# A change to a kernel

A Trainium2 kernel in raw Bass. Each change is traced through the code before it is run; then its result is given, and at the end why.

## The inputs

From the reference program:

~~~python
D_MODEL = 1024
BATCH = 1
SEQ = 512
DEPTH = 1
GDN_HEADS = 8
GDN_HEAD_DIM = 128
GDN_WIDTH = GDN_HEADS * GDN_HEAD_DIM
GDN_CHUNK = 64
CONV_K = 5
DIL_GROUPS = ((128, 1), (512, 4), (2048, 16))
DIL_N_GROUPS = 3
DIL_HEADS_PER_GROUP = 4
DIL_HEADS = DIL_N_GROUPS * DIL_HEADS_PER_GROUP
DIL_HEAD_DIM = 128
DIL_WIDTH = DIL_HEADS * DIL_HEAD_DIM
DIL_OUT_WIDTH = DIL_HEADS_PER_GROUP * DIL_HEAD_DIM
DIL_BLOCK = 64
REL_BUCKETS = 32
REL_MAX_DIST = 1024
D_FF = 4 * D_MODEL
EPS = 1e-6
NEG = -1e30
C_QA = 0
C_KA = C_QA + GDN_WIDTH
C_VA = C_KA + GDN_WIDTH
C_ZA = C_VA + GDN_WIDTH
C_AF = C_ZA + GDN_WIDTH
C_AB = C_AF + GDN_HEADS
C_BF = C_AB + GDN_HEADS
C_BB = C_BF + GDN_HEADS
C_QB = C_BB + GDN_HEADS
C_KB = C_QB + DIL_WIDTH
C_VB = C_KB + DIL_WIDTH
C_GA = C_VB + DIL_WIDTH
C_GB = C_GA + D_MODEL
IN_COLS = C_GB + D_MODEL
GRID_W = 64
HEAD_DIM = 64
RWKV_HEADS = 8
RWKV_WIDTH = RWKV_HEADS * HEAD_DIM
DECAY_RANK = 64
ICLR_RANK = 64
GATE_RANK = 128
NA_HEADS = 8
N_GROUPS = 4
def setup_inputs(seed=0):
    out = dict(first_inputs(seed))
    for name, value in second_inputs(seed + 1).items():
        if name != "x":
            out[name + "_2"] = value
    return out
def setup_inputs(seed=0):
    import zlib
    import numpy as np
    out = dict(_drawn_inputs(seed))
    spreads = {}
    factors = {'norm1_g_2': 5.305,
     'w_up_f_2': 3.574,
     'w_up_b_2': 3.596,
     'k_a_2': 2.777,
     'lnx_g_2': 64.0,
     'lnx_b_2': 64.0,
     'q_gain_2': 25.886,
     'k_gain_2': 27.119,
     'rpb_2': 31.662,
     'b_gate_2': 25.955,
     'norm2_g_2': 11.932,
     'b_router_group_2': 64.0,
     'b_router_expert_2': 28.2,
     'k_k_2': 7.341}
    for name, (base, spread) in spreads.items():
        noise = np.random.default_rng([zlib.crc32(name.encode()), seed]).standard_normal(out[name].shape)
        drawn = base * np.exp(spread * noise) if base else spread * noise
        out[name] = __import__('jax').numpy.asarray(drawn.astype(out[name].dtype))
    for name, factor in factors.items():
        out[name] = (out[name] * factor).astype(out[name].dtype)
    return out
~~~

## The kernel

This version passes the check below. Parts that the changes do not touch are left out, as marked.

~~~python
import math
from contextlib import ExitStack, contextmanager
from collections import namedtuple
import numpy as np
import concourse.bass as bass
from concourse import mybir
F32 = mybir.dt.float32
F32R = mybir.dt.float32r
ALU = mybir.AluOpType
ACT = mybir.ActivationFunctionType
AX = mybir.AxisListType.X
U32 = mybir.dt.uint32
ds = bass.ds
P = 128
T = 512
NT = T // P
D = 1024
# ... lines 18 to 30 left out
LINES, LINE = 9, 2 * P - 1
# ... lines 32 to 35 left out
NAROW, NAR = 64, 8
NEXP, NGRP, DE = 32, 4, 256
# ... lines 38 to 105 left out
    def link(self, ins):
        self.n += 1
        ins.then_inc(self.sem, 1)
        self.eng.wait_ge(self.sem, self.n)
# ... lines 110 to 113 left out
class Phase:
# ... lines 115 to 127 left out
    def sb(self, name, shape, dt=F32):
        return self.ctx.enter_context(self.nc.sbuf_tensor(f"{self.name}_{name}", shape, dt))
    def banks(self, n=8):
        return [self.ctx.enter_context(self.nc.psum_tensor(f"{self.name}_bank{i}", [P, 512], F32)) for i in range(n)]
# ... lines 132 to 140 left out
def norm_phase(nc, G, name, gain, first=None, gains=None, parts=None, early=()):
    with Phase(nc, name, "gain_in const_in set_ x_ready xsq xroot h_ready turned parted early_in chain") as ph:
# ... lines 143 to 148 left out
        bank = ph.banks()
        block = ph.block()
        done = 1 if gains is not None else 0
        own = lnw[:, 1 if gains is not None else 0]
# ... lines 153 to 168 left out
        def _(act):
            def squares(t):
                if first is not None:
                    act.wait_ge(x_in[t], 16)
                elif t >= 2:
                    act.wait_ge(s.x_ready, t - 1)
                act.activation(h[:, t, :], G.X[:, t, :], ACT.Square, accum_out=ss[:, 3, t:t + 1]).then_inc(s.xsq, 1)
                act.wait_ge(s.xsq, t + 1 - done)
                if first is not None:
                    act.wait_ge(s.set_, 4)
                act.activation(ss[:, 4, t:t + 1], ss[:, 3, t:t + 1], ACT.Sqrt, bias=G.eps[:, 0:1], scale=1.0 / D).then_inc(s.xroot, 1)
            def take(t):
                for half in range(2):
                    act.wait_ge(s.turned, 2 * t + half + 1)
                    dst = (G.hT[:] if parts is None else parts[0][:])[:, 4 * half:4 * half + 4, t * P:(t + 1) * P]
# ... lines 184 to 248 left out
    for half in range(2):
# ... lines 250 to 253 left out
def attention_phase(nc, G, w_in, rel_bias, hot, band, lines_dram, early):
    W9, CH = 9, 10
    with Phase(nc, "att", "small line_mm lines_ready lines_out toep h_h h_l hi lo proj copied logits logits_taken "
# ... lines 257 to 267 left out
        Y = G.Y[:].rearrange("p t d -> p (t d)")
        wr = Y[:, 0:2 * D].rearrange("p (b k c) -> p b k c", b=2, k=KT)
        PT = Y[:, 2 * D:2 * D + 12 * P].rearrange("p (b c) -> p b c", b=2)
        st = ph.sb("st", [P, SIG, 4])
        bank = ph.banks()
        block = ph.block()
        LW = LINE + 1
# ... lines 275 to 303 left out
        def _(pool):
            for r in range(DHG * W9):
# ... lines 306 to 315 left out
                if 5 <= r < 5 + DHG:
# ... lines 317 to 319 left out
                    src = bass.AP(tensor=lines_dram.tensor, offset=lines_dram.offset + h * LINES * LW,
# ... lines 321 to 323 left out
        def _(pe):
            def chunk(i, c):
# ... lines 326 to 328 left out
                dst = bank[g % 2]
# ... lines 330 to 343 left out
            def logits(a, tail=False):
                i, rho, b = a // SIG, a % SIG, a // SIG % 2
                pe.wait_ge(s.copied, i * CH + (CH if tail else 6))
                if a:
                    pe.wait_ge(s.logits_taken, a - 1 if tail and rho else a)
                b0, b1 = logits_banks(a, tail)
                pe.matmul(b0[:, :], q[b][:, 0, rho, :], k_[b][:, 0, :, :], start=True, stop=True)
                pe.matmul(b1[:, 0:P], q[b][:, 1, rho, :], k_[b][:, 1, rho, :], start=True, stop=True)
                pe.matmul(b1[:, P:2 * P], q[b][:, 2, rho, :], k_[b][:, 2, rho, :], start=True, stop=True).then_inc(s.logits, 1)
            def turn(a):
                pe.wait_ge(s.p_ready, a + 1)
                if a:
                    pe.wait_ge(s.pt_ready, a)
                for j in range(6):
                    ins = pe.transpose(bank[4 + j // 4][:, (j % 4) * P:(j % 4 + 1) * P], L[:, a % SIG, j * P:(j + 1) * P], G.c("ident"))
                ins.then_inc(s.turned, 1)
# ... lines 360 to 398 left out
        def _(act):
# ... lines 400 to 411 left out
            def copy(i, c):
# ... lines 413 to 416 left out
                src = bank[g % 2]
# ... lines 418 to 428 left out
            def turn(a):
                act.wait_ge(s.turned, a + 1)
                if a >= 2:
                    act.wait_ge(s.out, a - 1)
                act.activation(PT[:, a % 2, 0:512], bank[4][:, :], ACT.Copy)
                act.activation(PT[:, a % 2, 512:768], bank[5][:, 0:256], ACT.Copy).then_inc(s.pt_ready, 1)
# ... lines 435 to 519 left out
def products(pe, bank, left, right, pairs, start=True, stop=True):
    for n, (l, r) in enumerate(pairs):
        pe.matmul(bank, left(0, l), right(0, r), start=(start and n == 0), stop=False)
        pe.matmul(bank, left(0, l), right(1, r), start=False, stop=False)
        ins = pe.matmul(bank, left(1, l), right(0, r), start=False, stop=(stop and n == len(pairs) - 1))
# ... lines 525 to 530 left out
def gdn_phase(nc, G, w_in, dt_row, alog_row, convw, norm_col, hh, hl, gc_dram, nt_dram, inv_dram, early, gate_cols, gates_dram, logits_back):
    with Phase(nc, "gdn", "small h_h h_l ab abs_ sc1 sc2 sc3 gd cum cums expd gt turned gts gc_out gcb hi lo proj conv sq vs zs "
# ... lines 533 to 546 left out
        rn = ph.sb("rn", [P, 2, T])
        qT = ph.sb("qT", [P, T])
        kT = ph.sb("kT", [P, 2, T])
# ... lines 550 to 567 left out
        bank = ph.banks()
        block = ph.block()
        xr, yr, hr = (a.rearrange("p a b -> p (a b)") for a in (G.X[:], G.Y[:], G.hT[:]))
        TW = xr.rearrange("p (b m n c) -> p b m n c", b=2, m=4, n=NT)
# ... lines 572 to 580 left out
        raw = [first[0], first[1]] + [wr[:, r % 2] for r in range(2, nblocks)]
# ... lines 582 to 616 left out
        def _(sp):
# ... lines 618 to 627 left out
            def decay_rows(h):
# ... lines 629 to 631 left out
                src = bass.AP(tensor=gc_dram.tensor, offset=gc_dram.offset + h * 16 * P, ap=[[0, P], [1, 16 * P]])
# ... lines 633 to 642 left out
            for p in periods:
# ... lines 644 to 648 left out
                if h is not None:
# ... lines 650 to 652 left out
                    for b in range(NBLK):
                        c0 = slice(b * HB, (b + 1) * HB)
                        src = NTm[c0, h % 2].rearrange("p d n c -> p (d n) c")
# ... lines 656 to 668 left out
                if h is not None:
# ... lines 670 to 679 left out
                    for b in range(NBLK):
                        c0 = slice(b * HB, (b + 1) * HB)
                        dst = TW[c0, h % 2].rearrange("p m n c -> p (m n) c")
# ... lines 683 to 706 left out
        def _(pool):
# ... lines 708 to 712 left out
            def solve(h, between=None):
                pool.wait_ge(s.nt_out, 128 * (h + 1))
                pool.tensor_tensor(NTm[:, h % 2, 0], NTm[:, h % 2, 0], NTm[:, h % 2, 1], ALU.add).then_inc(s.nadd, 1)
                X = XX[:, 0]
# ... lines 717 to 786 left out
        def _(pe):
# ... lines 788 to 792 left out
            def fill(n):
                for _ in range(n):
                    if not todo:
                        return
                    r, k = todo.pop(0)
                    if k == 0:
                        pe.wait_ge(s.lo, r + 1)
                        if r >= 2:
                            pe.wait_ge(*emptied(r - 2))
                    if r == 0:
                        pe.wait_ge(s.h_l, k + 1)
                    ins = products(pe, bank[r % 2][:, :], lambda part, k: ws[:, r % 2, part, k, :], lambda part, k: (hh, hl)[part][:, k, :],
                                   [(k, k)], start=(k == 0), stop=(k == KT - 1))
                    if k == KT - 1:
                        ins.then_inc(s.proj, 1)
# ... lines 808 to 827 left out
            def squares(h):
                pe.wait_ge(s.sq, 2 * h + 1)
                if h == 0:
                    pe.wait_ge(s.gts, 1)
                elif h >= 2:
                    pe.wait_ge(s.r, 6 * (h - 1))
                    pe.wait_ge(s.vn, 8 * (h - 1))
                pe.matmul(bank[4][:, :], G.c("ones"), sq[:, 0, :], start=True, stop=True).then_inc(s.ssq, 1)
                pe.wait_ge(s.sq, 2 * h + 2)
                pe.matmul(bank[5][:, :], G.c("ones"), sq[:, 1, :], start=True, stop=True).then_inc(s.ssq, 1)
# ... lines 838 to 1100 left out
        def _(dve):
# ... lines 1102 to 1132 left out
            def take_yz(i, l):
                A, C, B, N = (TW[:, i % 2, m] for m in (AN, CT, BT, CN))
# ... lines 1135 to 1262 left out
def merge_from_logits(nc, G, name, w_a, w_b, gate_view, w_out, parts, gates_dram, wg, wa, sg, wb_room, out_room, gate_bias=None):
    ka, kb = w_a.shape[0] // P, w_b.shape[0] // P
    last = KT - 1
    with Phase(nc, name, "o_h o_l gate_h first_l second_l gate_in bias_in a_h a_l b_h b_l gate_mm a_mm b_mm sig part mixed next_in") as ph:
# ... lines 1267 to 1274 left out
        bank = ph.banks()
# ... lines 1276 to 1355 left out
        def _(act):
# ... lines 1357 to 1361 left out
            def high_b(q):
# ... lines 1363 to 1365 left out
                act.activation(wbs[:, q % 2, 0], wb[:, q % 2], ACT.Copy).then_inc(s.b_h, 1)
            def split(k):
                act.activation(oh[:, k, :], branch[k], ACT.Copy).then_inc(s.o_h, 1)
# ... lines 1369 to 1385 left out
            act.activation(wgs[:, 0, 0], wg[0], ACT.Copy).then_inc(s.gate_h, 1)
# ... lines 1387 to 1390 left out
            act.activation(wgs[:, 1, 0], wg[1], ACT.Copy).then_inc(s.gate_h, 1)
# ... lines 1392 to 1421 left out
def out_phase(nc, G, name, w_out, rows, gain, ms, out_room, branch_gain=None, parts=None, first_up=None, rows_dram=None, router=None):
    with Phase(nc, name, "w_h w_l m_h m_l done bsq mean broot gain_in x_ready xsq xroot h_ready turned parted up_in up_h up_l "
# ... lines 1424 to 1429 left out
        bank = ph.banks()
# ... lines 1431 to 1472 left out
        def _(pe):
# ... lines 1474 to 1477 left out
            def turn(t):
                pe.wait_ge(s.h_ready, t + 1)
                turn_rows(pe, bank[2 * t:2 * t + 2], h[:, t, :], G.c("ident"), s.turned)
            def route(t):
                if router is not None:
# ... lines 1483 to 1487 left out
                    ins.then_inc(s.logits, 1)
# ... lines 1489 to 1511 left out
        def _(act):
# ... lines 1513 to 1522 left out
            def squares(t):
                act.wait_ge(s.x_ready, t + 1)
                act.activation(h[:, t, :], G.X[:, t, :], ACT.Square, accum_out=ss[:, 3, t:t + 1]).then_inc(s.xsq, 1)
                act.wait_ge(s.xsq, t + 1)
                act.activation(ss[:, 4, t:t + 1], ss[:, 3, t:t + 1], ACT.Sqrt, bias=G.eps[:, 0:1], scale=1.0 / D).then_inc(s.xroot, 1)
            def take(t):
                for half in range(2):
                    act.wait_ge(s.turned, 2 * t + half + 1)
                    dst = (G.hT[:] if parts is None else parts[0][:])[:, 4 * half:4 * half + 4, t * P:(t + 1) * P]
                    act.activation(dst, four(bank[2 * t + half]), ACT.Copy).then_inc(s.parted, 1)
            for k in range(KT):
                act.wait_ge(w_ready[k % 4], 16 * (k // 4) + 16)
                act.activation(ws[:, k, 0], wr[:, out_room[k % 4], :], ACT.Copy).then_inc(s.w_h, 1)
                act.activation(ms[:, k, 0], G.mT[:, k, :], ACT.Copy).then_inc(s.m_h, 1)
# ... lines 1537 to 1544 left out
            else:
# ... lines 1546 to 1553 left out
                act.activation(ms[:, :, 0, 0:DE], first_up[0][:], ACT.Copy).then_inc(s.up_h, 1)
# ... lines 1555 to 1573 left out
        def _(dve):
# ... lines 1575 to 1578 left out
            def residual(t):
                if branch_gain is not None:
# ... lines 1581 to 1583 left out
                    for half in range(2):
                        c0 = slice(half * 512, (half + 1) * 512)
# ... lines 1586 to 1590 left out
                else:
                    dve.wait_ge(x_in[t], 16)
                    for half in range(2):
                        c0 = slice(half * 512, (half + 1) * 512)
# ... lines 1595 to 1602 left out
            def take(t):
                for half in range(2):
                    cols = slice(4 * half, 4 * half + 4), slice(t * P, (t + 1) * P)
                    dve.wait_ge(s.parted, 2 * t + half + 1)
                    dve.tensor_tensor(parts[1][:, cols[0], cols[1]], four(bank[2 * t + half]), parts[0][:, cols[0], cols[1]], ALU.subtract)
            def logits(t):
                if t == 0:
                    dve.wait_ge(s.route_in, 32)
                dve.wait_ge(s.logits, t + 1)
                dve.tensor_tensor(lg[:, t, :], bank[2 * t][:, 0:NGRP + NEXP], brt[:], ALU.add)
# ... lines 1613 to 1615 left out
            if branch_gain is None:
# ... lines 1617 to 1620 left out
                for t in range(2, NT):
                    residual(t)
                    normed(t)
                    if router is not None:
                        logits(t - 2)
                if router is not None:
                    logits(2)
                    logits(3)
# ... lines 1629 to 1645 left out
def ffn_phase(nc, G, groups, view_up, view_down, hh, hl, wu, wus0, gains, gain_rows):
    with Phase(nc, "ff", "up_in down_in up_h up_l down_h down_l up relu square he_h he_l down added gain_in "
# ... lines 1648 to 1653 left out
        bank = ph.banks()
# ... lines 1655 to 1725 left out
        def _(act):
            act.sem_inc(s.relu, 4)
            def high_up(i, j):
# ... lines 1729 to 1732 left out
                act.activation(wus[j][0], wu[:], ACT.Copy).then_inc(s.up_h, 1)
            def high_down(i, j):
# ... lines 1735 to 1737 left out
                act.activation(wds[:, j, 0], wd[:], ACT.Copy).then_inc(s.down_h, 1)
            def units(i, j):
# ... lines 1740 to 1752 left out
                act.activation(hes[:, j, 0], he, ACT.Copy).then_inc(s.he_h, 1)
# ... lines 1754 to 1826 left out
def router_phase(nc, G, lg, rows, expert, place, weight, weights):
    NR, PAD, ROUND = NGRP + NEXP, 16, 8388608.0
    with Phase(nc, "rt", "dif e1 e2 picked counted sel listed chain") as ph:
# ... lines 1830 to 1846 left out
        bank = ph.banks(3)
# ... lines 1848 to 1873 left out
        def _(dve):
# ... lines 1875 to 1910 left out
            for m in range(5):
                src, dst, at = sums[:, m % 2], sums[:, 1 - m % 2], PAD - (1 << m)
                c.link(dve.tensor_tensor(dst[:, PAD:PAD + NEXP], src[:, PAD:PAD + NEXP], src[:, at:at + NEXP], ALU.add))
# ... lines 1914 to 1967 left out
def moe_phase(nc, G, weights, rows, expert, rows_dram, y_dram):
    with Phase(nc, "moe", "turned hg_in act_s hid turned2 heT gu down y0 y1") as ph:
# ... lines 1970 to 1972 left out
        bank = ph.banks()
# ... lines 1974 to 2024 left out
        def _(pe):
            def turn(q):
                j = q % 2
                pe.wait_ge(h_in[j], q // 2 * 16 + 16)
                for half in range(2):
                    if q or half:
                        pe.wait_ge(s.act_s, q * 2 + half - 1)
                    for k in range(4):
                        kk = 4 * half + k
                        ins = pe.transpose(bank[half][:, k * P:(k + 1) * P], hg[:, j].rearrange("p (c k) -> p k c", k=KT)[:, kk], G.c("ident"))
                    ins.then_inc(s.turned, 1)
            def gate_up(q):
# ... lines 2037 to 2044 left out
                for k in range(KT):
                    for e in range(2):
                        half = slice(e * HALF, (e + 1) * HALF)
# ... lines 2048 to 2057 left out
            def down(q):
# ... lines 2059 to 2062 left out
                for half in range(2):
                    if q:
                        pe.wait_ge(s.y0 if half == 0 else s.y1, q)
                    for f in range(2):
                        for e in range(2):
                            r = slice(e * HALF, (e + 1) * HALF)
# ... lines 2069 to 2071 left out
            turn(0)
            gate_up(0)
            turn(1)
            for q in range(PAIRS):
# ... lines 2076 to 2078 left out
                if q + 2 < PAIRS:
                    turn(q + 2)
                down(q)
        @block.scalar
        def _(act):
            def rows_in(q):
                j = q % 2
                for half in range(2):
# ... lines 2087 to 2089 left out
                    act.activation(hgT[:, j, 4 * half:4 * half + 4, :], four(bank[half]), ACT.Copy).then_inc(s.act_s, 1)
# ... lines 2091 to 2096 left out
            def take(q):
# ... lines 2098 to 2101 left out
                act.activation(yo[:, j, 0:512], bank[5][:, :], ACT.Copy).then_inc(s.y0, 1)
# ... lines 2103 to 2171 left out
def grid_attention_phase(nc, G, w_in, rpb, gains, hh, hl, x_dram, early):
    PAIR, UNITS = 4, 8
    with Phase(nc, "na", "toep small hi lo proj copied sqd ssq lnd rn qk vtr vtok masked logits taken negmax expd "
               "p_ready turned pt out out_taken bias_ready spill early_in chain achain") as ph:
        s = ph.s
        w_ready = ph.sems("w_ready", 2)
        toep = ph.sems("toep", PAIR)
        ws = ph.sb("ws", [P, 2, 2, KT, P], F32R)
        bias = ph.sb("bias", [P, 8, 14, 64])
        gn = ph.sb("gn", [P, 2])
# ... lines 2182 to 2191 stand in the diff
        Y = G.Y[:].rearrange("p t d -> p (t d)")
        wr = Y[:, 0:2048].rearrange("p (b k c) -> p b k c", b=2, k=KT)
        L = Y[:, 2048:4096].rearrange("p (r c) -> p r c", r=4)
# ... lines 2195 to 2200 stand in the diff
                if r < 2:
                    sp.sem_inc(w_ready[r], 16)
                elif r < last:
                    sp.wait_ge(s.lo, r - 1)
                    c0 = cols[r % 3] + r // 3 * P
                    sp.dma_start(wr[:, r % 2], wv[:, :, c0:c0 + P]).then_inc(w_ready[r % 2], 16)
            def rows(i):
                for h in (2 * i, 2 * i + 1):
                    for half in range(2):
                        src = bass.AP(tensor=rpb.tensor, offset=rpb.offset + (h * 15 + 1 - half) * 127, ap=[[1, 64], [127, 14], [1, 64]])
                        sp.dma_start(bias[64 * half:64 * half + 64, h], src).then_inc(toep[i], 16)
            load(0)
            load(1)
            sp.dma_start(gn[:], gains).then_inc(s.small, 16)
# ... lines 2215 to 2220 left out
            for dst, view in early:
                sp.dma_start(dst, view).then_inc(s.early_in, 16)
# ... lines 2223 to 2230 left out
        def _(pe):
            todo = []
            def fill(n):
                for _ in range(n):
                    if not todo:
                        return
                    i, b, k = todo.pop(0)
                    r = 3 * i + b
                    if k == 0:
                        pe.wait_ge(s.lo, r + 1)
                        if b == 0 and i:
                            pe.wait_ge(s.vtok, i)
                        elif b == 1 and i:
                            pe.wait_ge(s.lnd, 2 * i)
                        elif b == 2:
                            pe.wait_ge(s.lnd, 2 * i + 1)
                    ins = products(pe, bank[b % 2][:, :], lambda part, k: ws[:, r % 2, part, k, :], lambda part, k: (hh, hl)[part][:, k, :],
                                   [(k, k)], start=(k == 0), stop=(k == KT - 1))
                    if k == KT - 1:
                        ins.then_inc(s.proj, 1)
            def squares(i, n):
                pe.wait_ge(s.sqd, 2 * i + n + 1)
                pe.matmul(bank[n][:, :], G.c("blk64"), sq[:, n, :], start=True, stop=True).then_inc(s.ssq, 1)
            def turn_v(i):
                pe.wait_ge(s.copied, 3 * i + 3)
                for n in range(NT):
                    ins = pe.transpose(bank[0][:, n * P:(n + 1) * P], raw[:, 2, n * P:(n + 1) * P], G.c("ident"))
                ins.then_inc(s.vtr, 1)
# ... lines 2259 to 2270 stand in the diff
                pe.wait_ge(s.p_ready, a + 1)
                if a >= 2:
                    pe.wait_ge(s.pt, a - 1)
                for n in range(NT):
# ... lines 2275 to 2313 stand in the diff
            c = Chain(act, s.achain)
            def higher(r):
                if r < last:
                    act.wait_ge(w_ready[r % 2], 16 * (r // 2) + 16)
                    if r >= 2:
                        act.wait_ge(s.proj, r - 1)
                    act.activation(ws[:, r % 2, 0], wr[:, r % 2], ACT.Copy).then_inc(s.hi, 1)
            def take(i, n):
                act.wait_ge(s.proj, 3 * i + n + 1)
                if n < 2 and i:
                    act.wait_ge(s.qk, 2 * i)
                elif n == 2 and i:
                    act.wait_ge(s.vtr, i)
                act.activation(raw[:, n, :], bank[n % 2][:, :], ACT.Copy).then_inc(s.copied, 1)
                if n < 2:
                    act.wait_ge(s.copied, 3 * i + n + 1)
                    act.activation(sq[:, n, :], raw[:, n, :], ACT.Square).then_inc(s.sqd, 1)
            def root(i, n):
                act.wait_ge(s.ssq, 2 * i + n + 1)
                act.activation(rn[:, n, :], bank[n][:, :], ACT.Ln, bias=G.eps[:, 0:1], scale=1.0 / 64).then_inc(s.lnd, 1)
                act.wait_ge(s.lnd, 2 * i + n + 1)
                act.activation(rn[:, n, :], rn[:, n, :], ACT.Exp, scale=-0.5).then_inc(s.rn, 1)
            def take_v(i):
                act.wait_ge(s.vtr, i + 1)
                if i >= 2:
                    act.wait_ge(s.out, UNITS * (i - 1))
                act.activation(v[:, i % 2], four(bank[0]), ACT.Copy).then_inc(s.vtok, 1)
            def exps(a):
                act.wait_ge(s.negmax, a + 1)
# ... lines 2343 to 2351 stand in the diff
            take(0, 0)
            higher(2)
            take(0, 1)
            higher(3)
            root(0, 0)
            root(0, 1)
            take(0, 2)
# ... lines 2359 to 2361 left out
            for i in range(PAIR):
                more = i + 1 < PAIR
                for m in range(UNITS):
                    a = UNITS * i + m
                    if a + 1 < PAIR * UNITS:
                        exps(a + 1)
                    turn(a)
                    if not more:
# ... lines 2370 to 2380 left out
                    elif m == 5:
                        take(i + 1, 2)
                        higher(3 * i + 7)
                    elif m == 6:
                        take_v(i + 1)
        @block.vector
        def _(dve):
# ... lines 2388 to 2401 stand in the diff
            def column_mask(i):
                dve.wait_ge(toep[i], 16 * 4)
                bf = bias[:, 2 * i:2 * i + 2].rearrange("p h x c -> p (h x) c")
                dve.tensor_tensor(bf, bf, G.c("colmask").unsqueeze(1).to_broadcast([P, 2 * 14, 64]), ALU.add).then_inc(s.masked, 1)
# ... lines 2406 to 2412 stand in the diff
                    dve.wait_ge(s.turned, a - 3)
                dve.wait_ge(s.logits, a + 1)
                dve.tensor_tensor(L[:, r, :].rearrange("p (x c) -> p x c", c=64), bank[2 + a % 3][:, :].rearrange("p (x c) -> p x c", c=64),
                                  bias[:, 2 * i + e, 6 - 2 * t:14 - 2 * t, :], ALU.add).then_inc(s.taken, 1)
                dve.wait_ge(s.taken, a + 1)
                c.link(dve.tensor_reduce(st[:, r, 0:1], L[:, r, :], AX, ALU.max))
                dve.tensor_scalar(st[:, r, 1:2], st[:, r, 0:1], -1.0, None, ALU.mult).then_inc(s.negmax, 1)
            def divide(a):
                if a >= PAIR * UNITS:
                    return
                r = a % 4
                dve.wait_ge(s.expd, a + 1)
                c.link(dve.reciprocal(st[:, r, 3:4], st[:, r, 2:3]))
                dve.tensor_scalar(L[:, r, :], L[:, r, :], st[:, r, 3:4], None, ALU.mult).then_inc(s.p_ready, 1)
            def take_out(i):
# ... lines 2428 to 2434 stand in the diff
            unit_q(0)
            unit_k(0)
            masked(0)
            masked(1)
            divide(0)
            for i in range(PAIR):
                for m in range(UNITS):
                    a = UNITS * i + m
# ... lines 2443 to 2453 left out
def rwkv_phase(nc, G, w_in, A, hh, hl, ob_dram, nt_dram, inv_dram, early, gate_cols, gates_dram, logits_back):
    HR, PAIR, LORA = 64, 4, 3
    with Phase(nc, "rw", "w_in small set_ spill hi lo proj mid shift th up lwa sg af cum ex sq ssq rnl rn ar bz gr_n ntm nt_out nt_in "
# ... lines 2457 to 2472 left out
        RV = ph.sb("RV", [P, 2, NT, P])
        TT = ph.sb("TT", [P, 4, 2, NT, P])
        kk = ph.sb("kk", [P, T])
        sq = ph.sb("sq", [P, T])
        rn = ph.sb("rn", [P, T])
# ... lines 2478 to 2491 left out
        bank = ph.banks()
        block = ph.block()
        xr, hr = (a.rearrange("p a b -> p (a b)") for a in (G.X[:], G.hT[:]))
        GA = xr[:, 0:2048].rearrange("p (e d n c) -> p e d n c", e=2, d=2, n=NT)
        NN = xr[:, 2048:4096].rearrange("p (d e n c) -> p d e n c", d=2, e=2, n=NT)
# ... lines 2497 to 2509 left out
        raw = [hr[:, q * D:q * D + D].rearrange("p (k c) -> p k c", k=KT) for q in range(2)]
# ... lines 2511 to 2535 left out
        def hd(e):
            return slice(HR * e, HR * e + HR)
# ... lines 2538 to 2555 left out
        def _(sp):
# ... lines 2557 to 2569 left out
            for dst, src in ((mul[:], A.mu_lora), (mu[:], A.mu_rkv), (par[:], A.rw_par), (a0[:], A.a0), (gup[:], A.g_up[0]),
                             (wup[0:HR, 0], A.w_up_f[0]), (wup[HR:P, 1], A.w_up_b[0]), (aup[0:HR, 0], A.a_up_f[0]),
                             (aup[HR:P, 1], A.a_up_b[0]), (w0[:, 0], bcast_rows(A.w0_f, 1, RW)), (w0[:, 1], bcast_rows(A.w0_b, 1, RW))):
                sp.dma_start(dst, src).then_inc(s.small, 16)
# ... lines 2574 to 2576 left out
            for p in periods:
# ... lines 2578 to 2596 left out
                if g is not None:
                    sp.wait_ge(s.ntm, 4 * g + 4)
                    for b in range(NBLK):
                        c0 = slice(b * HB, (b + 1) * HB)
                        src = NN[c0].rearrange("p d e n c -> p (d e n) c")
                        sp.dma_start(nt_rows[(b % 2) * 4 + b // 2], src[:, :, c0]).then_inc(s.nt_out, 16)
# ... lines 2603 to 2615 left out
                    for b in range(NBLK):
                        c0 = slice(b * HB, (b + 1) * HB)
                        dst = TT[c0].rearrange("p m e n c -> p (m e n) c")
                        sp.dma_start(dst[:, :, c0], inv_rows[(b % 2) * 4 + b // 2]).then_inc(s.inv_in, 16)
            sp.wait_ge(s.yy, PAIR - 1)
            for dst, view in early:
                sp.dma_start(dst, view).then_inc(s.gate_in, 16)
            sp.wait_ge(s.yz, 6 * PAIR)
            sp.wait_ge(s.gate_out, 16 * 4)
            for dst, q in logits_back:
                sp.dma_start(dst, gates_dram[q]).then_inc(s.gate_in, 16)
# ... lines 2627 to 2634 left out
        def _(pool):
            c = Chain(pool, s.pchain)
            def lower(q):
                if q < nblocks:
                    pool.wait_ge(s.hi, q + 1)
                    pool.tensor_tensor(ws[:, q % 2, 1], raw[q] if q < 2 else wr[:], ws[:, q % 2, 0], ALU.subtract).then_inc(s.lo, 1)
# ... lines 2641 to 2651 left out
            def solve(g):
                X = XX[:, 0]
# ... lines 2654 to 2703 left out
        def _(pe):
            todo = []
            def fill(n):
                for _ in range(n):
                    if not todo:
                        return
                    q, k = todo.pop(0)
                    if k == 0:
                        pe.wait_ge(s.lo, q + 1)
                        if q >= 2:
                            pe.wait_ge(*emptied(q - 2))
                        if q in begun[1:]:
                            g = begun.index(q)
                            pe.wait_ge(s.tok, 7 * g)
                            pe.wait_ge(s.vb, g)
                    ins = products(pe, bank[q % 2][:, :], lambda part, k: ws[:, q % 2, part, k, :], lambda part, k: (hh, hl)[part][:, k, :],
                                   [(k, k)], start=(k == 0), stop=(k == KT - 1))
                    if k == KT - 1:
                        ins.then_inc(s.proj, 1)
# ... lines 2723 to 2754 left out
            def squares(g):
                pe.wait_ge(s.sq, g + 1)
                pe.wait_ge(s.ex, 4 * g + 2)
                pe.matmul(bank[7][:, :], G.c("blk64"), sq[:], start=True, stop=True).then_inc(s.ssq, 1)
# ... lines 2759 to 2780 left out
            def gram(out, left, right, e):
                for n in range(NT):
                    c0 = slice(n * P, (n + 1) * P)
# ... lines 2784 to 2799 left out
            def gram_t(g, m):
# ... lines 2801 to 2810 left out
                for n in range(NT):
                    c0 = slice(n * P, (n + 1) * P)
# ... lines 2813 to 2816 left out
            def job(g, t):
# ... lines 2818 to 2828 left out
                elif t < 5:
# ... lines 2830 to 2832 left out
                    src = B(d) if t < 2 else Kz[:, d]
                    for n in range(NT):
                        ins = pe.transpose(b[:, n * P:(n + 1) * P], src[:, n * P:(n + 1) * P], G.c("ident"))
# ... lines 2836 to 2843 left out
            def values(g, d):
# ... lines 2845 to 2847 left out
                for n in range(NT):
                    for e in range(2):
                        c0 = slice(n * P, (n + 1) * P)
# ... lines 2851 to 2885 left out
            def outputs(i, st):
                for d in range(2):
                    n = chunk(d, st)
                    c0 = slice(n * P, (n + 1) * P)
# ... lines 2890 to 2897 left out
            fill(3 * KT)
            for o in range(16):
                up(o)
                fill(1 + o % 2)
            for p in periods:
                i, g = stages(p)
                todo = [(q, k) for q in range(begun[p + 1], begun[p + 2]) for k in range(KT)]
                if i is not None:
                    fill(16)
                    x_mm(i, 0)
                    fill(3)
                    yz_mm(i, 0)
                    fill(5 if g is not None else 3)
# ... lines 2911 to 2913 left out
                fill(3 if g is not None else 2)
                if i is not None:
                    yz_mm(i, 1)
                fill(5 if g is not None else 3)
# ... lines 2918 to 2921 left out
                fill(3 if g is not None else 2)
                if g is not None:
                    squares(g)
# ... lines 2925 to 2927 left out
                fill(5 if g is not None else 3)
                if g is not None:
                    cums(g, 3)
                if i is not None:
                    for st in range(NT):
# ... lines 2933 to 2938 left out
                        if g is None:
                            fill(2)
                        states(i, st)
                        outputs(i, st)
                        if g is None:
                            fill(1)
# ... lines 2945 to 2957 left out
                if g is None:
                    fill(2)
# ... lines 2960 to 2972 left out
                if g is None:
                    fill(2)
# ... lines 2975 to 2993 left out
        def _(act):
            def higher(q):
                if q < nblocks:
# ... lines 2997 to 2999 left out
                    act.activation(ws[:, q % 2, 0], raw[q] if q < 2 else wr[:], ACT.Copy).then_inc(s.hi, 1)
            def middle(q):
# ... lines 3002 to 3005 left out
                act.activation(goal(q), bank[number[q] % 2][:, :], ACT.Copy, scale=tap(q, 1)).then_inc(s.mid, 1)
# ... lines 3007 to 3019 left out
            def root(g):
                act.wait_ge(s.ssq, g + 1)
                act.activation(rn[:], bank[7][:, :], ACT.Ln, bias=G.eps[:, 2:3]).then_inc(s.rnl, 1)
                act.wait_ge(s.rnl, g + 1)
                act.activation(rn[:], rn[:], ACT.Exp, scale=-0.5).then_inc(s.rn, 1)
# ... lines 3025 to 3028 left out
            def gate(u):
# ... lines 3030 to 3033 left out
                act.activation(gst[:], bank[q % 2][:, :], ACT.Copy).then_inc(s.gs, 1)
            def take(g, t):
                act.wait_ge(s.job, 7 * g + t + 1)
                src = four(bank[(g + t) % 2])
                if t == 0 and g == 0:
                    act.wait_ge(s.spill, 16)
                if t == 2:
                    act.activation(vz[:, 0:HR], bank[(g + t) % 2][:, 0:HR], ACT.Copy)
                dst = (tk[:, 0, 0], tk[:, 1, 0], vtok[:], tk[:, 0, 1], tk[:, 1, 1], RV[:, 0], RV[:, 1])[t]
                act.activation(dst, src, ACT.Copy).then_inc(s.tok, 1)
# ... lines 3044 to 3074 left out
            for p in periods:
# ... lines 3076 to 3109 left out
                if i is not None:
                    for st in range(NT):
                        for d in range(2):
                            act.wait_ge(s.uu, 8 * i + 2 * st + d + 1)
                            act.activation(un[:, d, st % 2, :], bank[3 + 2 * d][:, 0:P], ACT.Copy, scale=-1.0).then_inc(s.un, 1)
# ... lines 3115 to 3120 left out
                    act.activation(ysb[:], bank[6][:, :], ACT.Copy).then_inc(s.yc, 1)
# ... lines 3122 to 3135 left out
                if i is not None:
                    act.wait_ge(s.var, i + 1)
                    act.activation(rn[:], bank[7][:, :], ACT.Ln, bias=G.eps[:, 1:2], scale=1.0 / HR).then_inc(s.rvl, 1)
                    act.wait_ge(s.rvl, i + 1)
                    act.activation(rn[:], rn[:], ACT.Exp, scale=-0.5).then_inc(s.rv, 1)
# ... lines 3141 to 3148 left out
        def _(dve):
            c = Chain(dve, s.chain)
            def neighbours(q):
                dve.wait_ge(s.mid, q + 1)
                dst, src = goal(q), bank[number[q] % 2]
                c.link(dve.scalar_tensor_tensor(dst[:, 1:T], src[:, 0:T - 1], tap(q, 0), dst[:, 1:T], ALU.mult, ALU.add))
                dve.scalar_tensor_tensor(dst[:, 0:T - 1], src[:, 1:T], tap(q, 2), dst[:, 0:T - 1], ALU.mult, ALU.add).then_inc(s.shift, 1)
# ... lines 3156 to 3173 left out
            def unit(g):
                dve.wait_ge(s.rn, g + 1)
                c.link(dve.scalar_tensor_tensor(kk[:], rkv[:, 1, :], par[:, g, 0:1], rn[:], ALU.mult, ALU.mult))
# ... lines 3177 to 3187 left out
            def systems(g, e):
                for d in range(2):
                    m = 2 * e + d
                    dve.wait_ge(s.gr_n, 4 * g + m + 1)
                    src = four(bank[(g % 2, 7, 1 - g % 2, g % 2)[m]])
                    dve.tensor_tensor((NTc, Xs)[d][:, e], src, over4(strict[d]), ALU.mult).then_inc(s.ntm, 1)
# ... lines 3194 to 3204 left out
            def masks(g, a, z):
                for m in range(a, z):
# ... lines 3207 to 3215 left out
                    dst = temp[d][:, e] if kind else GA[:, e, d]
                    dve.tensor_tensor(dst, four(bank[2 + m % 4]), over4(strict[d] if kind == 1 else incl[d]), ALU.mult).then_inc(s.gm, 1)
# ... lines 3218 to 3221 left out
            def states(i, st):
                for d in range(2):
                    by = sc[:, i % 2, d, chunk(d, st):chunk(d, st) + 1]
                    dve.wait_ge(s.su, 6 * i + 2 * st + d + 1)
                    src = bank[2 + 2 * d][:, P:2 * P]
                    if st:
                        c.link(dve.tensor_tensor(St[:, d, :], S[:, d, (st - 1) % 2, :], src, ALU.add))
                        src = St[:, d, :]
                    dve.scalar_tensor_tensor(S[:, d, st % 2, :], src, by, G.c("blk64"), ALU.mult, ALU.mult).then_inc(s.st, 1)
# ... lines 3231 to 3367 left out
def branches(nc, G, n):
    with nc.sbuf_tensor(f"obT{n}", [P, NT, T], F32) as G.obT, nc.sbuf_tensor(f"oaT{n}", [P, KT, T], F32) as G.oaT:
        yield
def build(nc, A, out):
    lines_dram = nc.dram_tensor("bias_lines", (4, LINES * (LINE + 1)), F32, kind="Internal").ap()
    rows_dram = nc.dram_tensor("token_rows", (T, D), F32, kind="Internal").ap()
    gc_dram = nc.dram_tensor("decay_rows", (P, P), F32, kind="Internal").ap()
# ... lines 3375 to 3382 left out
    with ExitStack() as ctx:
        G = Shared()
        G.const = ctx.enter_context(nc.sbuf_tensor("const", [P, NCONST], F32))
        G.X = ctx.enter_context(nc.sbuf_tensor("X", [P, NT, D], F32))
        G.hT = ctx.enter_context(nc.sbuf_tensor("hT", [P, KT, T], F32))
        G.c = lambda n, a=0, b=None: G.const[:, CC[n][0] + a:CC[n][0] + (CC[n][1] if b is None else b)]
        G.eps = ctx.enter_context(nc.sbuf_tensor("eps", [P, 4], F32))
        G.Y = ctx.enter_context(nc.sbuf_tensor("Y", [P, NT, D], F32))
# ... lines 3391 to 3396 left out
        logits, gate_room = (G.X[:].rearrange("p a b -> p (a b)")[:, a:a + 2 * D].rearrange("p (j n t) -> p j n t", j=2, n=2) for a in (0, 2 * D))
# ... lines 3398 to 3401 left out
        with nc.sbuf_tensor("obT1", [P, NT, T], F32) as G.obT:
# ... lines 3403 to 3405 left out
            with nc.sbuf_tensor("oaT1", [P, KT, T], F32) as G.oaT, nc.sbuf_tensor("hh1", [P, KT, T], F32R) as hh, \
                    nc.sbuf_tensor("hl1", [P, KT, T], F32R) as hl:
# ... lines 3408 to 3415 left out
        with nc.sbuf_tensor("split1", [P, KT, 2, T], F32R) as ms, nc.sbuf_tensor("hh3", [P, KT, T], F32R) as hh, \
                nc.sbuf_tensor("hl3", [P, KT, T], F32R) as hl, nc.sbuf_tensor("wu", [P, KT, DE], F32) as wu:
# ... lines 3418 to 3422 left out
        with branches(nc, G, 2):
            with nc.sbuf_tensor("hh2", [P, KT, T], F32R) as hh, nc.sbuf_tensor("hl2", [P, KT, T], F32R) as hl:
# ... lines 3425 to 3433 left out
        logits = ctx.enter_context(nc.sbuf_tensor("logits", [P, NT, NGRP + NEXP], F32))
        with nc.sbuf_tensor("split2", [P, KT, 2, T], F32R) as ms:
# ... lines 3436 to 3469 left out
~~~

## The check

Each version is built for the chip and then run in the instruction-level simulator with its race detector on. The run must end, and the outputs must be finite and agree with the reference within bounds. A version can fail by a data race, a semaphore race, a deadlock, NaN or inf, wrong values, a read of memory that it has not written, or a refusal by the build. The simulator fills memory that was never written with NaN and refuses most reads of bytes that still belong to an earlier tile.

## Change 1, to the kernel above

~~~diff
--- before.py
+++ after.py
@@ -2182,10 +2182,10 @@
         raw = ph.sb("raw", [P, 3, T])
         sq = ph.sb("sq", [P, 2, T])
         rn = ph.sb("rn", [P, 2, T])
-        qz = ph.sb("qz", [P, 2, 2, T])
+        qT = ph.sb("qT", [P, 2, T])
         kT = ph.sb("kT", [P, 2, T])
         v = ph.sb("v", [P, 2, NT, P])
-        PT = ph.sb("PT", [P, 2, T])
+        PT = ph.sb("PT", [P, 4, T])
         st = ph.sb("st", [P, 4, 4])
         bank = ph.banks()
         block = ph.block()
@@ -2195,6 +2195,10 @@
         cols = (N_Q, N_K, N_V)
         wv = w_in.rearrange("(k p) c -> p k c", p=P)
         last = 3 * PAIR
+        def unit(a):
+            return a // UNITS, a % 2, a % UNITS // 2
+        def own(e):
+            return slice(64 * e, 64 * e + 64)
         @block.sync
         def _(sp):
             def load(r):
@@ -2259,12 +2263,16 @@
             def logits(a):
                 if a >= PAIR * UNITS:
                     return
-                i, e, t = a // UNITS, a % UNITS // 4, a % 4
+                i, _, t = unit(a)
                 pe.wait_ge(s.qk, 2 * i + 2)
-                if a >= 3:
-                    pe.wait_ge(s.taken, a - 2)
-                pe.matmul(bank[2 + a % 3][:, :], qz[:, i % 2, e, t * P:(t + 1) * P], kT[:, i % 2, :],
-                          start=True, stop=True).then_inc(s.logits, 1)
+                if a >= 2:
+                    pe.wait_ge(s.taken, a - 1)
+                for half in range(2):
+                    c0 = slice(half * 256, half * 256 + 256)
+                    for e in range(2):
+                        ins = pe.matmul(bank[2 + (a + e) % 3][:, c0], qT[own(e), i % 2, t * P:(t + 1) * P], kT[own(e), i % 2, c0], start=True, stop=True)
+                        if half:
+                            ins.then_inc(s.logits, 1)
             def turn(a):
                 if a >= PAIR * UNITS:
                     return
@@ -2275,39 +2283,44 @@
                     ins = pe.transpose(bank[5 + a % 2][:, n * P:(n + 1) * P], L[:, a % 4, n * P:(n + 1) * P], G.c("ident"))
                 ins.then_inc(s.turned, 1)
             def values(a):
-                i, e, t = a // UNITS, a % UNITS // 4, a % 4
-                pe.wait_ge(s.pt, a + 1)
+                i, _, t = unit(a)
+                pe.wait_ge(s.pt, a + 2)
                 pe.wait_ge(s.vtok, i + 1)
                 if a % UNITS == 0 and i:
                     pe.wait_ge(s.out_taken, i)
                 for n in range(NT):
-                    ins = pe.matmul(bank[7][64 * e:64 * e + 64, t * P:(t + 1) * P], v[:, i % 2, n, 64 * e:64 * e + 64],
-                                    PT[:, a % 2, n * P:(n + 1) * P], start=(n == 0), stop=(n == NT - 1))
-                ins.then_inc(s.out, 1)
+                    for e in range(2):
+                        ins = pe.matmul(bank[7][own(e), t * P:(t + 1) * P], v[:, i % 2, n, own(e)],
+                                        PT[:, (a + e) % 4, n * P:(n + 1) * P], start=(n == 0), stop=(n == NT - 1))
+                        if n == NT - 1:
+                            ins.then_inc(s.out, 1)
             todo = [(0, b, k) for b in range(3) for k in range(KT)]
             fill(16)
             squares(0, 0)
             squares(0, 1)
             fill(8)
             turn_v(0)
-            for a in range(3):
-                logits(a)
+            logits(0)
+            logits(2)
             turn(0)
+            turn(1)
             for i in range(PAIR):
                 more = i + 1 < PAIR
                 todo = [(i + 1, b, k) for b in range(3) for k in range(KT)] if more else []
-                for m in range(UNITS):
+                for m in range(0, UNITS, 2):
                     a = UNITS * i + m
                     if more and m == 2:
                         squares(i + 1, 0)
                     if more and m == 6:
                         turn_v(i + 1)
-                    fill((3, 3, 3, 2, 2, 0, 0, 0)[m])
-                    turn(a + 1)
-                    logits(a + 3)
-                    fill((3, 2, 2, 2, 2, 0, 0, 0)[m])
-                    if more and m == 3:
+                    logits(a + 4)
+                    fill((4, 4, 2, 0)[m // 2])
+                    turn(a + 2)
+                    fill((4, 3, 2, 0)[m // 2])
+                    if more and m == 4:
                         squares(i + 1, 1)
+                    turn(a + 3)
+                    fill((3, 2, 0, 0)[m // 2])
                     values(a)
         @block.scalar
         def _(act):
@@ -2343,9 +2356,9 @@
                 act.activation(L[:, a % 4, :], L[:, a % 4, :], ACT.Exp, bias=st[:, a % 4, 1:2], accum_out=st[:, a % 4, 2:3]).then_inc(s.expd, 1)
             def turn(a):
                 act.wait_ge(s.turned, a + 1)
-                if a >= 2:
-                    act.wait_ge(s.out, a - 1)
-                act.activation(PT[:, a % 2, :], bank[5 + a % 2][:, :], ACT.Copy).then_inc(s.pt, 1)
+                if a >= 4:
+                    act.wait_ge(s.out, a - 3)
+                act.activation(PT[:, a % 4, :], bank[5 + a % 2][:, :], ACT.Copy).then_inc(s.pt, 1)
             higher(0)
             act.preload_act_table_set("natural_log_exp_and_others")
             higher(1)
@@ -2388,14 +2401,10 @@
             c = Chain(dve, s.chain)
             def unit_q(i):
                 dve.wait_ge(s.rn, 2 * i + 1)
-                dst = qz[:, i % 2].rearrange("p e (r c) -> p e r c", c=NAROW)
-                src, by = (a.rearrange("p (r c) -> p r c", c=NAROW)[:, :, ::-1] for a in (raw[:, 0, :], rn[:, 0, :]))
+                dst, src, by = (a.rearrange("p (r c) -> p r c", c=NAROW) for a in (qT[:, i % 2, :], raw[:, 0, :], rn[:, 0, :]))
                 if i >= 2:
                     dve.wait_ge(s.logits, UNITS * (i - 1))
-                for e in range(2):
-                    own = slice(64 * e, 64 * e + 64)
-                    ins = dve.scalar_tensor_tensor(dst[own, e], src[own], gn[own, 0:1], by[own], ALU.mult, ALU.mult)
-                ins.then_inc(s.qk, 1)
+                dve.scalar_tensor_tensor(dst, src[:, :, ::-1], gn[:, 0:1], by[:, :, ::-1], ALU.mult, ALU.mult).then_inc(s.qk, 1)
             def unit_k(i):
                 dve.wait_ge(s.rn, 2 * i + 2)
                 dve.scalar_tensor_tensor(kT[:, i % 2, :], raw[:, 1, :], gn[:, 1:2], rn[:, 1, :], ALU.mult, ALU.mult).then_inc(s.qk, 1)
@@ -2406,7 +2415,7 @@
             def masked(a):
                 if a >= PAIR * UNITS:
                     return
-                i, e, t, r = a // UNITS, a % UNITS // 4, a % 4, a % 4
+                (i, e, t), r = unit(a), a % 4
                 if a % UNITS == 0:
                     dve.wait_ge(s.masked, i + 1)
                 if a >= 4:
@@ -2428,7 +2437,6 @@
                 dve.wait_ge(s.out, UNITS * (i + 1))
                 src = bank[7][:, :].rearrange("p (r c) -> p r c", c=NAROW)[:, :, ::-1]
                 dve.tensor_scalar(G.obT[:, i, :].rearrange("p (r c) -> p r c", c=NAROW), src, 1.0, None, ALU.mult).then_inc(s.out_taken, 1)
-            c.link(dve.memset(qz[:], 0.0))
             dve.wait_ge(s.small, 16)
             c.link(dve.tensor_scalar(gn[:, 0:1], gn[:, 0:1], 64 ** -0.5, None, ALU.mult))
             column_mask(0)
~~~

### Trace

1. The diff, hunk by hunk.
 - Buffers: `qz` [P,2,2,T] becomes `qT` [P,2,T], and `PT` grows from 2 slots to 4.
 - Helpers: `unit(a)` gives (i, a%2, a%8//2), and `own(e)` gives partitions 64e..64e+63.
 - PE `logits`: handles a pair of units, K=64 row tiles, banks 2..4, waits `taken` and `qk`.
 - PE `values`: handles a pair into bank 7, waits `pt` at a+2, increments `out` twice.
 - PE loop: steps by two, with `logits(a + 4)`, `turn(a + 2)`, `squares(i + 1, 1)`, `turn(a + 3)` and new fill counts.
 - ACT `turn`: slot a%4, waits `out` at a-3.
 - DVE: `unit_q` writes all of `qT` in one instruction, `masked` uses the new unit order, and the memset of `qz` goes.

2. Space. `qz` was 2*2*512*4 = 8192 bytes per partition and `qT` is 4096. `PT` goes from 4096 to 8192. The net growth is zero.

3. Is `qT` fully written before it is read? `unit_q` writes `qT[:, i % 2, :]` on all 128 partitions from `raw` and `rn`, with the row order reversed on both inputs as before. The memset only supplied the zero halves. The new matmul contracts only `own(e)` on both operands, so those zeros are no longer needed. Both operands start at partition 0 or 64. The scalar `gn[:, 0:1]` is [P,1]. Reuse at i>=2 waits `logits` at 8(i-1), which is the full count of period i-2.

4. Logits banks. Pair 0 uses banks 2 and 3. Pair 2 uses 2+2%3=4 and 2+3%3=2; `pe.wait_ge(s.taken, a - 1)` asks for 1, so unit 0 has left bank 2. Pair 4 uses banks 3 and 4 and waits for 3, so units 1 and 2 have been taken. Pair 8 uses 2+8%3=4 and 2+9%3=2; the last users were unit 5 (bank 4) and unit 6 (bank 2), and the wait is for 7. The rotation is covered.

5. Do different row tiles meet in one bank? The Trainium skill's PSUM page says two TensorE writes from different row tiles of one tiling mode into one bank and quadrant at the same time collide. Within a pair, e=0 always targets one bank and e=1 another. Across pairs, the `taken` wait puts a DVE read between the writers of a reused bank. Each half is a closed product with `start=True, stop=True`, so clearing the bank's bits in the second half loses no data. `logits` rises by one on each second-half matmul, and PE matmuls complete in program order, so value a+1 covers both halves of unit a.

6. Values. Two accumulation groups are open at once in bank 7, e=0 on partitions 0..63 and e=1 on 64..127. The PSUM page makes a zero region bank by written quadrants, and calls groups in different quadrants independent. Bits for quadrants 0,1 and 2,3 are therefore cleared separately. `out` gains 2 per pair, 8 per period, which agrees with `dve.wait_ge(s.out, UNITS * (i + 1))`.

7. `PT` slots. `values(0)` waits `pt` 2 and reads slots 0 and 1. ACT `turn(4)` rewrites slot 0 after `out` 1, and `turn(5)` rewrites slot 1 after `out` 2. For banks 5 and 6, PE `turn(a)` still waits `pt` at a-1, which is the copy of unit a-2. Covered.

8. Start of the PE loop, i=0. Before it: `logits(0)`, `logits(2)`, `turn(0)`, `turn(1)`. At m=0: `logits(4)` waits `taken` 3, then fill 4, `turn(2)`, fill 4, `turn(3)`, fill 3, `values(0)`; 11 pieces are done. At m=2: `squares(1, 0)` (block 0 of the next period is finished at 8), `logits(6)` waits `taken` 5, fill 4, `turn(4)`, fill 3, `turn(5)`, fill 2, `values(2)`; 20 pieces are done. The piece (1, 2, 0) comes at index 16, in the fill of 3, and waits `lnd` at 3, that is `root(1, 0)`, whose `squares(1, 0)` is already issued. The DVE loop body at 2443-2453 is left out, so its order of `masked` and `divide` cannot be confirmed; nothing printed blocks so far.

9. m=4, i=0, a=4. The first PE call is `logits(a + 4)` = `logits(8)`. `unit(8)` gives i=1, so `pe.wait_ge(s.qk, 2 * i + 2)` waits for `qk` 4. Who supplies 4? `unit_q(0)` and `unit_k(0)` give 2, `unit_q(1)` gives 3 and `unit_k(1)` gives 4. The question is whether `unit_k(1)` can run at this point.

10. `unit_k(1)` waits `dve.wait_ge(s.rn, 2 * i + 2)` = 4. The fourth `rn` increment comes from `root(1, 1)`, which waits `act.wait_ge(s.ssq, 2 * i + n + 1)` = 4. `ssq` has 2 from period 0 and 1 from `squares(1, 0)`. The fourth increment is the matmul in `squares(1, 1)`.

11. Where is `squares(1, 1)` issued? It stands under `if more and m == 4:`, after `logits(a + 4)`, a fill, `turn(a + 2)` and another fill in the same trip. PE handles its stream in program order, and its semaphore wait for `qk` 4 precedes that matmul. The chain is: PE `qk` 4 → DVE `unit_k(1)` → ACT `root(1, 1)` → `ssq` 4 → PE `squares(1, 1)`, behind the blocked wait. That is a cycle.

12. Does the old order explain why this did not arise? It issued `logits(a + 3)` with a+3=8 at m=5, while `squares(i + 1, 1)` ran at m=3. The new lead of four at m=4 comes before the moved squares. The PE reorder window only pulls weight loads forward and does not move a matmul past a wait.

13. Could hidden lines close it? Every printed increment of `ssq`, `rn` and `qk` lies in `squares`, `root`, `unit_q` and `unit_k`. Reordering calls on DVE or ACT cannot produce `ssq` 4 without the PE matmul. The condition `more` is true at i=0, so the cycle is met in the first period.

14. Weighing. The bank rotation, `PT` slots, quadrant groups and removed zeros all hold in the printed lines. The certain fault is the circular wait at `logits(8)`, independent of timing. The forecast is that PE stops waiting for `qk` 4, and ACT and DVE then stop behind it: a deadlock.

Verdict before the run: it deadlocks (chance of passing: 3 in 100).

### Result

The version deadlocked.

~~~text
DeadlockException: Deadlock detected!
simulate(): machine quiescent with 15 timeline(s) still parked — deadlock:
  Core 0: ACT waits for PE, PE waits for DVE, DVE waits for ACT.
  The program has branches, so an instruction said to be still to come may never run.
  Core 0: ACT is stuck at I-10777 (Activation, kernel.py:2346): na_ssq (Sem107) is 3 and must be >= 4. PE I-10158 (Matmult, kernel.py:2257) would add 1, but comes 22 instructions after I-10134, where PE is stuck; 4 more instructions would add to it.
  Core 0: PE is stuck at I-10134 (EventSemaphore, j
~~~

## Trying a fix

Steps 9 to 11 found it: `na_ssq` stays 3 because `squares(1, 1)`, ACT's missing increment, follows PE's blocked `logits(8)`; the PE line is cut. It must precede that call. A second such cycle would exist if, in the left-out DVE loop, `divide(9)` came behind `take_out(0)`, which needs `values(6)`: `turn(9)` needs `divide(9)`.

~~~diff
--- before.py
+++ after.py
@@ -2312,4 +2312,6 @@
                     if more and m == 2:
                         squares(i + 1, 0)
+                    if more and m == 4:
+                        squares(i + 1, 1)
                     if more and m == 6:
                         turn_v(i + 1)
@@ -2318,9 +2320,7 @@
                     turn(a + 2)
                     fill((4, 3, 2, 0)[m // 2])
-                    if more and m == 4:
-                        squares(i + 1, 1)
-                    turn(a + 3)
                     fill((3, 2, 0, 0)[m // 2])
                     values(a)
+                    turn(a + 3)
         @block.scalar
         def _(act):
~~~

At m=4, 20 pieces are issued, so block 1 is complete and `squares(1, 1)` can obtain `sqd` 4 before `logits(8)` waits. `values(a)` needs only `pt` a+2, hence turns up to a+1, so it may precede `turn(a + 3)`. That puts the `out` increments that `take_out` waits for ahead of `turn(a + 3)`. Counts and space are unchanged. The risks are the hidden positions of ACT and DVE calls and a race that the deadlock hid; both look smaller than the chance of passing. Chance of passing: 82 in 100.

The patched version passed the check.

The pass bears out that issuing `squares(i + 1, 1)` before `logits(a + 4)` removes the reported cycle; the patched version was not run on a chip. Moving `turn(a + 3)` behind `values(a)` adds an unproven order: it rests on a guess at the left-out DVE loop, and no run tested it alone. "`values(a)` needs only `pt` a+2" is false: it also waits for `vtok` and, at the start of each period after the first, `out_taken`.

## Why change 1 failed

The rule comes from the code and the message: a wait holds back everything later on its engine, so the awaited increment must not depend on any of it. Before the change, `squares(i + 1, 1)` at `m == 3` preceded the crossing logits at m=5. Such a cycle would hang a chip too (not run): the Trainium skill's page on debugging hangs names unsatisfiable waits as a cause, and TensorE's window only pulls weight loads ahead.

The trace in hindsight. The trace's forecast was right, and by the true cause. Steps 9 to 11 decided it, and they hold. Step 1 says that `unit_q` writes all of `qT` in one instruction; it writes the slot `i % 2`, on all partitions. Step 3 is loose in saying "the row order reversed": `[:, :, ::-1]` reverses the 64 columns within each row, and the rows keep their order.

Step 8's doubt rested on left-out lines. The patched version shows no further deadlock there, but it also moves `turn(a + 3)`, so its pass neither confirms nor refutes the second cycle that the try supposed. Steps 4 to 7, on banks, row tiles, quadrant groups and `PT` slots, agree with the simulator pass, which proves nothing about the chip. Step 13 rightly did not need the hidden lines, since the missing `ssq` increment is a PE matmul.

To carry over. When a change lengthens how far ahead an engine issues work for the next period, find the first call that crosses the period and follow its wait back through the other engines. No increment that the chain cannot do without may come from an instruction placed later on the waiting engine. The same holds for any wait that a change moves earlier, or whose supplier it moves later.
